# A change to a kernel

A Trainium2 kernel in raw Bass. Each change is traced through the code before it is run; then its result is given, and at the end why.

## The inputs

From the reference program:

~~~python
D_MODEL = 1024
BATCH = 1
SEQ = 512
DEPTH = 1
CTX_LEN = 256
GRID_W = 64
EPS = 1e-6
MIX_WIDTH = D_MODEL
GLA_WIDTH = MIX_WIDTH // 2
DIFF_WIDTH = MIX_WIDTH - GLA_WIDTH
GLA_HEADS = 4
GLA_DV = GLA_WIDTH // GLA_HEADS
GLA_DK = GLA_DV // 2
GLA_QK = GLA_HEADS * GLA_DK
GLA_GATE_RANK = 16
GLA_GATE_NORM = 16.0
GLA_CHUNK = 64
DIFF_HEADS = 4
DIFF_DV = DIFF_WIDTH // DIFF_HEADS
DIFF_DH = DIFF_DV // 2
ROPE_BASE = 10000.0
ROPE_AXIS_DIM = DIFF_DH // 2
Q_BLOCK = 128
FFN_HIDDEN = ((8 * D_MODEL // 3 + 255) // 256) * 256
IN_SIZES = (GLA_QK, GLA_QK, GLA_WIDTH, GLA_WIDTH, 2 * GLA_GATE_RANK, DIFF_WIDTH, DIFF_WIDTH, DIFF_WIDTH)
W_IN_COLS = sum(IN_SIZES)
POOL_WINDOWS = (2, 4, 8, 16)
N_POOL_GROUPS = len(POOL_WINDOWS)
POOL_GROUP_DIM = D_MODEL // 8
POOL_W = N_POOL_GROUPS * POOL_GROUP_DIM
FOX_HEADS = 8
FOX_HEAD_DIM = 64
FOX_W = FOX_HEADS * FOX_HEAD_DIM
OFF_POOL = 0
OFF_Q = OFF_POOL + POOL_W
OFF_K = OFF_Q + FOX_W
OFF_V = OFF_K + FOX_W
OFF_F = OFF_V + FOX_W
def setup_inputs(seed=0):
    out = dict(first_inputs(seed))
    for name, value in second_inputs(seed + 1).items():
        if name != "x":
            out[name + "_2"] = value
    return out
def setup_inputs(seed=0):
    import zlib
    import numpy as np
    out = dict(_drawn_inputs(seed))
    spreads = {}
    factors = {'b_mod': 3.4,
     'norm1_g': 7.922,
     'gla_gate_bias': 7.413,
     'gla_norm_g': 8.0,
     'diff_q_norm_g': 8.0,
     'diff_k_norm_g': 8.0,
     'diff_lambda_q': 7.992,
     'diff_lambda_k': 7.442,
     'diff_norm_g': 64.0,
     'norm2_g': 7.656,
     'conv_b_2': 64.0,
     'mix_pre_g_2': 8.0,
     'mix_post_g_2': 8.0,
     'b_forget_2': 4.08,
     'pool_scale_2': 8.0,
     'w_fox_br_2': 2.722,
     'xa_pre_g_2': 8.0,
     'xa_post_g_2': 26.093,
     'mem_g_2': 8.0,
     'ffn_pre_g_2': 8.0,
     'ffn_post_g_2': 28.455}
    for name, (base, spread) in spreads.items():
        noise = np.random.default_rng([zlib.crc32(name.encode()), seed]).standard_normal(out[name].shape)
        drawn = base * np.exp(spread * noise) if base else spread * noise
        out[name] = __import__('jax').numpy.asarray(drawn.astype(out[name].dtype))
    for name, factor in factors.items():
        out[name] = (out[name] * factor).astype(out[name].dtype)
    return out
~~~

## The kernel

This version passes the check below. Parts that the changes do not touch are left out, as marked.

~~~python
import itertools
import math
from collections import namedtuple
from contextlib import ExitStack
import numpy as np
import concourse.bass as bass
from concourse import mybir
F32 = mybir.dt.float32
F32R = mybir.dt.float32r
U8 = mybir.dt.uint8
ALU = mybir.AluOpType
ACT = mybir.ActivationFunctionType
AX = mybir.AxisListType
D = 1024
S = 512
# ... lines 16 to 26 left out
        ("b_forget_2", 1), ("lam_q", 2), ("lam_k", 2)]
VCOL = {}
_at = 0
for _n, _c in VECS:
# ... lines 31 to 37 stand in the diff
        plan.append((key, w, c0, cn, k0, nk, raw))
    def mt(key, w, c0, nk, cn=128):
        for k0 in range(0, nk, 8):
            add(key + (k0,), w, c0, cn, k0, min(8, nk - k0))
    def tok(key, w, c0):
        for k0 in range(0, 8, 2):
            add(key + (k0,), w, c0, 512, k0, 2)
    tok(("gv",), "w_in", 512)
    mt(("gd",), "w_in", 1536, 8, 32)
    for i in range(2):
        mt(("gk", i), "w_in", 256 + 128 * i, 8)
    tok(("dv",), "w_in", 2592)
    for i in range(4):
        mt(("dk", i), "w_in", 2080 + 128 * i, 8)
    for i in range(2):
        mt(("gq", i), "w_in", 128 * i, 8)
    for i in range(4):
        mt(("gr", i), "w_in", 1024 + 128 * i, 8)
    for i in range(4):
        mt(("dq", i), "w_in", 1568 + 128 * i, 8)
    for m in range(8):
        mt(("wo", m), "w_out", 128 * m, 8)
    for half in range(2):
        if half == 0:
            tok(("f1w",), "w_ffn_in", (0, FF))
        for j in range(11 * half + (0 if half else 2), 11 * half + 11):
            mt(("f1g", j), "w_ffn_in", 128 * j, 8)
            mt(("f1u", j), "w_ffn_in", FF + 128 * j, 8)
# ... lines 66 to 70 left out
    for i in range(4):
        mt(("zq", i), "w_in_2", 512 + 128 * i, 8)
        mt(("zk", i), "w_in_2", 1024 + 128 * i, 8)
    for i in range(4):
        mt(("zu", i), "w_in_2", 128 * i, 8)
    for m in range(8):
        mt(("gp", m), "w_in_2", 2056 + 128 * m, 8)
        if m == 0:
            add(("pw",), "pool_w_2", 0, 128, 0, 4)
        mt(("pb", m), "w_pool_br_2", 128 * m, 4)
    for m in range(8):
        mt(("gf", m), "w_in_2", 3080 + 128 * m, 8)
    for m in range(8):
        mt(("fb", m), "w_fox_br_2", 128 * m, 4)
    for m in range(8):
        mt(("mo", m), "w_mix_out_2", 128 * m, 8)
    for m in range(4):
        mt(("mk", m), "w_xkv_2", 128 * m, 8)
    tok(("mv",), "w_xkv_2", 512)
    tok(("xq",), "w_xq_2", 0)
    for m in range(8):
        mt(("xo", m), "w_xo_2", 128 * m, 4)
    for half in range(2):
        if half == 0:
            tok(("f2w",), "w_up_2", (0, FF))
        for j in range(11 * half + (0 if half else 2), 11 * half + 11):
            mt(("f2g", j), "w_up_2", 128 * j, 8)
            mt(("f2u", j), "w_up_2", FF + 128 * j, 8)
# ... lines 99 to 106 stand in the diff
        self.e = e
        self.met = {}
    def wait_ge(self, sem, value):
        if value > self.met.get(id(sem), 0):
            self.met[id(sem)] = value
            self.e.wait_ge(sem, value)
Sems = namedtuple("Sems", [
    "cc", "vec", "cm", "x", "const", "out",
    "hi", "lo_v", "lo_g", "used",
    "act", "dve",
# ... lines 117 to 123 stand in the diff
    "hnq", "hnt", "hnc", "hns", "hng", "hnv", "hno",
    "lsub", "lexp", "lmul", "lp", "lat", "hop", "hosq", "hov", "mg", "rsilu",
    "kqh", "kql", "fqh", "fql", "cbp", "cbs", "sc", "mx", "ng", "ex", "drec", "dnl", "dw", "fst", "pwv", "pwg",
    "tp", "ta", "pv", "dev", "dsq", "dft", "dfh", "dfl", "mixh", "mixl", "ofh", "ofl",
# ... lines 128 to 131 left out
class Order:
    def __init__(self, names):
        self.value = {n: i + 1 for i, n in enumerate(names)}
    def __getitem__(self, name):
        return self.value[name]
JOBS = (["ctx", "x"] + [f"dk{i}{p}" for i in range(4) for p in "xc"] + ["h0", "h1", "dq0", "dq1", "dq2", "dq3",
        "h2", "h3", "d0", "d1", "d2", "d3", "norm2", "mixpre", "mem", "mixpost", "xapre", "xapost", "ffnpre", "ffnpost"])
def build(nc, ap, out):
# ... lines 140 to 146 stand in the diff
            return ctx.enter_context(nc.semaphore(name))
        def place(name, shape, dt, at):
            with ExitStack() as own:
                own.enter_context(nc.sbuf_tensor(name + "_at", [128, at // 4], F32))
                return own.enter_context(nc.sbuf_tensor(name, [128] + list(shape), dt))
# ... lines 152 to 160 left out
        ident = fix("ident", [128])
        ones = fix("ones", [128])
        bones = fix("bones", [128])
# ... lines 164 to 169 left out
        gup = fix("gup", [512])
        modv = fix("modv", [48, 2])
        gsv = fix("gsv", [4, 8])
        small = fix("small", [64])
# ... lines 174 to 178 left out
        R = [fix(f"R{i}", [512]) for i in range(2)]
# ... lines 180 to 188 left out
        def work(name, shape, dt, kb):
            assert kb * KB + int(np.prod(shape)) * 4 <= WN, (name, kb, WN / KB)
            return place(name, shape, dt, W0 + int(kb * KB))
        def over_x(name, shape, kb):
            return place(name, shape, F32, XT0 + kb * KB)
        def bank(b, n=512, c=0):
            return pall[:, 512 * b + c:512 * b + c + n]
        def v(name, i=0, n=1):
            c = VCOL[name][0] + i
            return vec[:, c:c + n]
        def f(a):
            return a.bitcast(F32)
        def win(a):
# ... lines 202 to 215 stand in the diff
        hch = work("hch", [8, 256], F32R, 32)
        hcl = work("hcl", [8, 256], F32R, 40)
        Kd = work("Kd", [4, 768], F32, 48)
        Vd = work("Vd", [6, 512], F32, 60)
# ... lines 220 to 230 left out
        S_ = work("S_", [2, 2, 4, 128], F32, 40)
# ... lines 232 to 236 left out
        AT = work("AT", [2, 512], F32, 122)
        Kh = [work(f"Kh{i}", [768], F32R, a) for i, a in enumerate((94, 72))]
        Kl = [work(f"Kl{i}", [768], F32R, a + 3) for i, a in enumerate((94, 72))]
        Qh = [work(f"Qh{i}", [512], F32R, a + 6) for i, a in enumerate((94, 72))]
        Ql = [work(f"Ql{i}", [512], F32R, a + 8) for i, a in enumerate((94, 72))]
# ... lines 242 to 244 left out
        PT = [work(f"PT{i}", [6, 128], F32, a) for i, a in enumerate((88, 91, 44))]
        acc = work("acc", [512], F32, 124)
# ... lines 247 to 268 left out
        cb = [work(f"cb{i}", [512], F32, 118 + 2 * i) for i in range(2)] + [R[1], tmp[3]]
# ... lines 270 to 291 left out
        MT = [work(f"MT{i}", [2, 128], F32, 20 + i) for i in range(3)]
        h5h = work("h5h", [8, 512], F32R, 0)
        h5l = work("h5l", [8, 512], F32R, 16)
        ch = work("ch", [11, 512], F32R, 32)
        cl = work("cl", [11, 512], F32R, 54)
# ... lines 297 to 303 stand in the diff
        offs = [0]
        for (_, _, _, cn, _, nk, _) in plan:
            offs.append(offs[-1] + 128 * cn * nk)
        on_pool = {1, 2} | set(range(J[("dk", 2, 0)], J[("wo", 0, 0)] + 1))
        lo_count = [sum((i in on_pool) == (j in on_pool) for i in range(j + 1)) for j in range(len(plan))]
        def lo_done(j):
            return (s.lo_g if j in on_pool else s.lo_v), lo_count[j]
        def cols(j):
            return plan[j][3] * plan[j][5]
        NORMS = ([("A", i) for i in range(16)] + [("n2", i) for i in range(8)] + [("mixpre", i) for i in range(8)]
                 + [("mem", i) for i in range(8)] + [("xapre", i) for i in range(8)] + [("ffnpre", i) for i in range(8)])
        nt_at = Order(NORMS)
        by_pool = {(n, i) for n in ("mixpre", "xapre", "ffnpre") for i in range(1, 8, 2)}
        ml_at = Order([n for n in NORMS if n not in by_pool])
# ... lines 318 to 326 stand in the diff
                 ("gk", 1, 0): (15, 18), ("dv", 0): (18, 21), ("dv", 2): (21, 24), ("dv", 4): (24, 27),
                 ("dv", 6): (27, 32)}
        fills = []
        for half in range(2):
# ... lines 331 to 337 left out
        at = {n: i % 8 for i, n in enumerate(fills)}
# ... lines 339 to 342 left out
        for i, n in enumerate(p[:2] for p in parts if p[2] == 0):
# ... lines 344 to 348 left out
        at |= {n: i % 8 for i, n in enumerate(fills)}
        fills = [("xo", m) for m in range(8)] + ["xapost", "ffnpre"]
        for half in range(2):
# ... lines 352 to 356 left out
        at |= {n: i % 8 for i, n in enumerate(fills)}
# ... lines 358 to 376 left out
        def _(e):
            w = Waits(e)
            def load(j):
                if j >= 4:
                    w.wait_ge(*lo_done(j - 4))
                src = ap["weights"][offs[j]:offs[j + 1]].rearrange("(p n) -> p n", p=128)
                e.dma_start(raw[j % 4][:, 0:cols(j)], src).then_inc(s_raw[j % 4], 16)
# ... lines 384 to 390 stand in the diff
                if n == 8:
                    e.dma_start(xT[:, :, :], ap["x"]).then_inc(s.x, 16)
                if n == 12:
# ... lines 394 to 396 left out
            for dst, name in consts:
                e.dma_start(dst, ap[name]).then_inc(s.const, 16)
            for j in range(4, NU):
# ... lines 400 to 405 left out
        def _(e):
            w = Waits(e)
            a = itertools.count(1).__next__
            table = ["silu"]
            made = [0]
            def use_exp():
                if table[0] != "exp":
                    e.preload_act_table_set("natural_log_exp_and_others")
                    table[0] = "exp"
            def hi(upto):
                for j in range(made[0], min(upto + 1, NU)):
# ... lines 417 to 422 left out
            def root(name, m, n, dim):
# ... lines 424 to 426 left out
                w.wait_ge(s.p_sum, k)
                e.activation(r, m, ACT.Ln, bias=eps, scale=1.0 / dim).then_inc(s.act, 1)
# ... lines 429 to 433 left out
            def square_of(g, k, x):
                if k == 0:
                    e.activation(acc[:, :], x, ACT.Square).then_inc(s.sqa, 1)
                    return
# ... lines 438 to 451 stand in the diff
                elif q >= 4:
                    w.wait_ge(s.sqs, adds(q - 4))
                dst = tmp[q % 4] if q % 8 else first
                e.activation(dst[:, 0:n], src[:, q % 8, :], ACT.Square).then_inc(s.sq, 1)
            w.wait_ge(s.g_const, 1)
# ... lines 457 to 462 stand in the diff
                w.wait_ge(s.mt, nt_at["A", i])
                e.activation(dst, tmp[i % 4][:, 0:n], ACT.Identity, bias=modv[:, k, ctx_:ctx_ + 1]).then_inc(s.mh, 1)
                if i in (1, 3, 7):
                    hi(i // 3)
            def load_mods(i0, i1):
                for i in range(i0, min(i1, 32)):
                    w.wait_ge(s.md, i - 3)
                    e.dma_start(mraw[i % 4][:, :], ap["wmod"][16 + i]).then_inc(s_m[4 + i % 4], 16)
            def gate(i):
# ... lines 472 to 474 left out
                e.activation(G1[:, :], bank(2, 768), ACT.Identity, bias=v("gla_gate_bias", 2 * z + hp)).then_inc(s.g1, 1)
# ... lines 476 to 481 left out
                e.activation(G2[:, :], G2[:, :], ACT.Ln, bias=1.0).then_inc(s.gl, 1)
            w.wait_ge(s.mt, nt_at["A", 14])
# ... lines 484 to 494 left out
            e.activation(small[:, 4:6], bank(6, 2), ACT.Exp).then_inc(s.lam_a, 1)
# ... lines 496 to 510 left out
            w.wait_ge(s.g_const, 3)
# ... lines 512 to 526 left out
            def key_squares(i):
                b = 2 * (i % 2)
                used(("dk", i, 0))
                if i:
                    w.wait_ge(s.p_sum, job[f"dk{i - 1}x"])
                e.activation(tmp[0][:, :], bank(b), ACT.Square).then_inc(s.hnq, 1)
                if i:
                    w.wait_ge(s.p_sum, job[f"dk{i - 1}c"])
# ... lines 535 to 588 left out
            def query_square(i):
                used(("dq", i, 0))
                w.wait_ge(s.p_sum, job[f"dq{i - 1}" if i else "dk3x"])
# ... lines 592 to 612 left out
            e.activation(rS[:, :, :], rS[:, :, :], ACT.Silu).then_inc(s.rsilu, 1)
# ... lines 614 to 712 left out
            def split_norm(name, h_, bias=None):
                for k in range(8):
                    w.wait_ge(s.mt, nt_at[name, k])
                    if bias is None:
                        e.activation(h_[:, k, :], tmp[k % 4][:, :], ACT.Copy).then_inc(s.mh, 1)
                    else:
                        e.activation(h_[:, k, :], tmp[k % 4][:, :], ACT.Identity, bias=bias(k)).then_inc(s.mh, 1)
            split_norm("n2", h2h, lambda k: modv[:, 24 + k, 0:1])
            for half in range(2):
                for jj in range(11 * half, 11 * half + 11):
# ... lines 723 to 732 left out
                    e.activation(tmp[jj % 2][:, :], ffn_bank("f1w", ("f1g", "f1u"), 0, jj), ACT.Silu).then_inc(s.sil, 1)
# ... lines 734 to 759 left out
            e.activation(tmp[0][0:8, :], bank(at["zf"])[0:8, :], ACT.Identity, bias=v("b_forget_2")[0:8, :]).then_inc(s.zfb, 1)
# ... lines 761 to 766 left out
            e.activation(tmp[1][0:8, :], tmp[1][0:8, :], ACT.Ln, bias=1.0).then_inc(s.zfl, 1)
# ... lines 768 to 805 left out
            def fox_sums(h):
# ... lines 807 to 811 left out
                e.activation(cb[h % 4][:, :], bank(4 if h == 1 else 5), ACT.Copy).then_inc(s.cbs, 1)
# ... lines 813 to 825 left out
            for t in range(18):
# ... lines 827 to 831 left out
                if t < 16:
                    for i in (2 * t, 2 * t + 1):
# ... lines 834 to 838 left out
                        e.activation(p, p, ACT.Exp, bias=sd[:, c + 1:c + 2], accum_out=sd[:, c + 2:c + 3]).then_inc(s.ex, 1)
# ... lines 840 to 867 left out
            def mem_part(i):
                w.wait_ge(s.mt, nt_at["mem", i])
# ... lines 870 to 900 left out
            for k in range(8):
                w.wait_ge(s.mt, nt_at["xapre", k])
# ... lines 903 to 936 left out
            def conv(i, b, col):
# ... lines 938 to 941 left out
                e.activation(tmp[i % 4][:, :], b, ACT.Identity, bias=v("conv_b_2", col), scale=v("conv_w_2", 88 + col)).then_inc(s.ca, 1)
# ... lines 943 to 977 left out
        def _(e):
# ... lines 979 to 991 left out
            def newton(name, m, n, dim):
# ... lines 993 to 995 left out
                e.scalar_tensor_tensor(W[:, 0:n], m, EPS * dim, W[:, 0:n], ALU.add, ALU.mult).then_inc(s.rsum, 1)
# ... lines 997 to 1001 left out
            def add_square(g, k):
                if 1 <= k <= 6:
                    w.wait_ge(s.sqa, 8 * g + k + 1)
                    w.wait_ge(s.sqadd, 6 * g + k - 1)
                    e.tensor_tensor(acc[:, :], acc[:, :], tmp[(k - 1) % 3][:, :], ALU.add).then_inc(s.sqadd, 1)
            for q in range(16):
                if q % 8:
                    n, sum_ = (256, acc_c) if q < 8 else (512, acc)
                    w.wait_ge(s.sq, q + 1)
                    w.wait_ge(s.sqs, adds(q) - 1)
                    e.tensor_tensor(sum_[:, 0:n], sum_[:, 0:n], tmp[q % 4][:, 0:n], ALU.add).then_inc(s.sqs, 1)
# ... lines 1013 to 1023 stand in the diff
                                           ALU.mult).then_inc(s.dve, 1)
                d()
                w.wait_ge(s.dve, d())
            def first_norm(i):
# ... lines 1028 to 1030 left out
                w.wait_ge(s.p_sum, job["x"])
                e.scalar_tensor_tensor(tmp[i % 4][:, 0:n], (cmT if c else xT)[:, k, :], gsv[:, c, k:k + 1],
                                       inv("ctx" if c else "x", n), ALU.mult, ALU.mult).then_inc(s.mt, 1)
            def first_rest(i):
# ... lines 1035 to 1037 left out
                e.scalar_tensor_tensor((hcl if c else hxl)[:, k, :], tmp[i % 4][:, 0:n], modv[:, k, c:c + 1],
                                       f((hch if c else hxh)[:, k, :]), ALU.add, ALU.subtract).then_inc(s.ml, 1)
# ... lines 1040 to 1049 left out
            w.wait_ge(s.cb, 3)
            def dots2(key):
                for i in range(*DOTS2[key]):
                    w.wait_ge(s_m[4 + i % 4], 16 * (i // 4 + 2))
                    r = mraw[i % 4][:, :]
                    e.tensor_tensor_reduce(r, r, cbx[:, :], 1.0, 0.0, ALU.mult, ALU.add,
                                           accum_out=modv[:, 16 + i, 0:1]).then_inc(s.md, 1)
            def gate(i):
# ... lines 1058 to 1062 left out
                e.scalar_tensor_tensor(G2[:, :], G2[:, :], -0.0625, G1[:, :], ALU.mult, ALU.add).then_inc(s.dve, 1)
                w.wait_ge(s.dve, d())
                last = win(Fc[:, z, hp, :])[:, :, 127]
                if z == 0:
                    e.tensor_tensor_scan(Fc[:, 0, hp, :], rmask[:, :], G2[:, :], 0.0, ALU.mult, ALU.add).then_inc(s.dve, 1)
                    w.wait_ge(s.dve, d())
                    e.tensor_copy(totb[:, 0, hp, :], last).then_inc(s.tot, 1)
                else:
                    e.tensor_tensor(G1[:, 1:768], G2[:, 0:767], rmask[:, 1:768], ALU.mult).then_inc(s.dve, 1)
# ... lines 1072 to 1074 left out
                    e.tensor_tensor_scan(Fc[:, 1, hp, :], rmask[:, :], G1[:, :], 0.0, ALU.mult, ALU.add).then_inc(s.dve, 1)
                    w.wait_ge(s.dve, d())
                    e.tensor_tensor(totb[:, 1, hp, :], last, win(G2[:, :])[:, :, 127], ALU.add).then_inc(s.tot, 1)
# ... lines 1078 to 1080 left out
            e.tensor_tensor(small[:, 2:4], v("lam_q", 0, 2), v("lam_k", 0, 2), ALU.mult).then_inc(s.lam_v, 1)
            w.wait_ge(s.lam_a, 1)
            e.tensor_tensor(small[:, 6:7], small[:, 5:6], small[:, 4:5], ALU.subtract).then_inc(s.dve, 1)
            w.wait_ge(s.dve, d())
            e.tensor_scalar(small[:, 7:8], small[:, 6:7], -LAM_INIT, None, ALU.add).then_inc(s.lam_v, 1)
# ... lines 1086 to 1092 left out
            def key_gap(hp):
                w.wait_ge(s.md, 32)
# ... lines 1095 to 1128 left out
            def state(i):
# ... lines 1130 to 1135 left out
                for k in range(1, 5):
                    to = own if k == 1 else S_[:, z, hp, order[k + 1], :]
                    frm = own if k <= 2 else S_[:, z, hp, order[k], :]
                    add = bank(6, 128, 128 * k) if k < 4 else bank(7, 128)
                    w.wait_ge(s.stv, 5 * i + k)
                    e.scalar_tensor_tensor(to, frm, dect[:, z, hp, order[k]:order[k] + 1], add, ALU.mult,
                                           ALU.add).then_inc(s.stv, 1)
# ... lines 1143 to 1176 left out
            def level_scores(n):
                hp, lev = n // 8, n % 8
                for sub in range(2):
                    src, dst = win(bank(6 + sub)), win(AT[:, sub, :])
# ... lines 1181 to 1185 left out
                    else:
                        w.wait_ge(s.g_const, 3)
                        w.wait_ge(s.lat, 2 * (n - 1) + sub + 1)
                        m = lmask[:, lev - 1, :].unsqueeze(1).to_broadcast([128, 4, 128])
                        e.copy_predicated(dst, m, src).then_inc(s.lat, 1)
# ... lines 1191 to 1208 left out
            for n in range(16):
# ... lines 1210 to 1213 left out
                if n == 9:
                    out_norm(0)
                    w.wait_ge(s.const, CONST)
                    e.tensor_tensor(modv[:, 16:48, 0], modv[:, 16:48, 0], v("b_mod", 16, 32), ALU.add).then_inc(s.mod2, 1)
                    w.wait_ge(s.mod2, 1)
                    e.scalar_tensor_tensor(gsv[:, 2, :], modv[:, 32:40, 0], 1.0, v("norm2_g", 0, 8), ALU.add,
                                           ALU.mult).then_inc(s.mod2, 1)
# ... lines 1221 to 1259 left out
            for n in range(20):
# ... lines 1261 to 1264 left out
                if 1 <= n <= 16:
# ... lines 1266 to 1270 left out
                    e.scalar_tensor_tensor(e0[:, :], e0[:, :], sd[:, col + 3:col + 4], e1[:, :], ALU.mult,
                                           ALU.add).then_inc(s.dw, 1)
# ... lines 1273 to 1289 left out
            w.wait_ge(s.mod2, 2)
            for m in range(8):
                lo(J[("wo", m, 0)] + 2)
                used(("wo", m, 0))
                e.scalar_tensor_tensor(xT[:, m, :], bank(m % 6), modv[:, 16 + m, 0:1], xT[:, m, :], ALU.mult,
                                       ALU.add).then_inc(s.xw, 1)
# ... lines 1296 to 1298 left out
            def second_norm(k):
# ... lines 1300 to 1302 left out
                e.scalar_tensor_tensor(tmp[k % 4][:, :], xT[:, k, :], gsv[:, 2, k:k + 1], r, ALU.mult, ALU.mult).then_inc(s.mt, 1)
# ... lines 1304 to 1312 left out
            for half in range(2):
# ... lines 1314 to 1327 left out
                for m in range(8):
# ... lines 1329 to 1331 left out
                    e.scalar_tensor_tensor(xT[:, m, :], bank(at["f1d", half, m]), modv[:, 40 + m, 0:1], xT[:, m, :], ALU.mult,
                                           ALU.add).then_inc(s.xw, 1)
                    if half:
                        add_square(1, m)
            def pre_norm(name, gain, h_, l_, units=()):
                for k in range(9):
                    if k < 8:
# ... lines 1339 to 1341 left out
                        e.scalar_tensor_tensor(tmp[k % 4][:, :], xT[:, k, :], v(gain, k), r, ALU.mult, ALU.mult).then_inc(s.mt, 1)
# ... lines 1343 to 1361 left out
            e.tensor_tensor_scan(cT[0:8, :], tmp[0][0:8, :], tmp[0][0:8, :], 0.0, ALU.add, ALU.bypass).then_inc(s.idb, 1)
# ... lines 1363 to 1376 left out
            for i in range(4):
# ... lines 1378 to 1380 left out
                for j in range(i + 1):
# ... lines 1382 to 1384 left out
                    e.tensor_tensor(s_[:, g:512], cur[:, g:512], cur[:, 0:512 - g], ALU.add).then_inc(s.dve, 1)
# ... lines 1386 to 1464 left out
            for m in range(8):
# ... lines 1466 to 1469 left out
                for i in ((), (0,), (1,), (2,), (3,), (4,), (5, 6), (7,))[m]:
# ... lines 1471 to 1474 left out
                    e.scalar_tensor_tensor(t, memT[:, i, :], v("mem_g_2", i), r, ALU.mult, ALU.mult).then_inc(s.mt, 1)
                    w.wait_ge(s.mh, nt_at["mem", i])
                    e.tensor_tensor(MNl[:, i, :], t, f(MNh[:, i, :]), ALU.subtract).then_inc(s.ml, 1)
            def post(g, name, gain, mid=None):
                for k in range(8):
# ... lines 1480 to 1483 left out
                    if k % 3:
                        w.wait_ge(s.yn, post0[g] + k + 1)
                        e.tensor_tensor(xT[:, k, :], xT[:, k, :], y1[:, k, :], ALU.add).then_inc(s.xw, 1)
# ... lines 1487 to 1532 left out
            def conv(i, b, col):
                t = tmp[i % 4][:, :]
                w.wait_ge(s.ca, i + 1)
                e.scalar_tensor_tensor(t[:, 1:512], b[:, 0:511], v("conv_w_2", 44 + col), t[:, 1:512], ALU.mult,
                                       ALU.add).then_inc(s.dve, 1)
                w.wait_ge(s.dve, d())
                e.scalar_tensor_tensor(t[:, 2:512], b[:, 0:510], v("conv_w_2", col), t[:, 2:512], ALU.mult,
                                       ALU.add).then_inc(s.cv, 1)
            for half in range(2):
# ... lines 1542 to 1556 left out
                for m in range(8):
                    lo(J[("f2d", half, m, 8)] + 2)
                    if half:
                        used(("f2d", 1, m, 8))
                        w.wait_ge(s.y, 16 + m + 1)
                        e.tensor_tensor(y1[:, m, :], y1[:, m, :], bank(at["f2d", 1, m]), ALU.add).then_inc(s.yn, 1)
# ... lines 1563 to 1566 left out
        def _(e):
# ... lines 1568 to 1572 left out
            e.memset(eps, EPS).then_inc(s.g_const, 1)
            e.memset(ones[:, :], 1.0).then_inc(s.g_const, 1)
# ... lines 1575 to 1577 left out
            e.tensor_copy(lmask[:, :, :], lmf[:, :, :]).then_inc(s.g_const, 1)
            def rotated(i, dst):
# ... lines 1580 to 1583 left out
                e.tensor_tensor(dst, tmp[2][:, :], tmp[3][:, :], ALU.add).then_inc(s.hno, 1)
# ... lines 1585 to 1635 left out
            def add_y(g, y0):
                for k in range(0, 8, 3):
                    w.wait_ge(s.yn, y0 + k + 1)
                    e.tensor_tensor(xT[:, k, :], xT[:, k, :], y1[:, k, :], ALU.add).then_inc(s.xg, 1)
# ... lines 1640 to 1646 left out
            for m in range(8):
                w.wait_ge(s.mr, 8 + m + 1)
                e.tensor_tensor(merged[:, m, :], merged[:, m, :], tmp[m % 2][:, :], ALU.add).then_inc(s.gadd, 1)
# ... lines 1650 to 1660 left out
        def _(e):
            w = Waits(e)
            freed = {b: [] for b in range(8)}
            def fill(b):
                for sem_, value in freed[b]:
                    w.wait_ge(sem_, value)
# ... lines 1667 to 1670 left out
            def gemm(keys, outs, ready, nk=8, between=None):
                k = 0
                for key in keys:
                    j = J[key]
                    a, b = unit(j)
                    for kk in range(plan[j][5]):
                        ready(k)
                        for o_, xh, xl in outs:
                            e.matmul(o_, a[:, kk, :], xh(k), start=(k == 0), stop=False)
                            e.matmul(o_, a[:, kk, :], xl(k), start=False, stop=False)
                            mm = e.matmul(o_, b[:, kk, :], xh(k), start=False, stop=(k == nk - 1))
                        k += 1
                        if kk == plan[j][5] - 1:
                            mm.then_inc(s.used, 1)
                        if between and k == 4:
                            between()
            def wide(name, banks, xh, xl, ready):
                for k in range(8):
# ... lines 1689 to 1691 left out
                    for i, o_ in enumerate(banks):
# ... lines 1693 to 1697 left out
                        mm = e.matmul(bank(o_), b[:, k % 2, c], xh(k), start=False, stop=(k == 7))
                    if k % 2:
                        mm.then_inc(s.used, 1)
            def tokens(name, k, banks, xh, xl, ready):
                j = J[(name, k)]
                a, b = unit(j)
                for kk in range(2):
                    for i, o_ in enumerate(banks):
                        if k + kk == 0:
                            fill(o_)
                        ready(k + kk, i)
                        h_, l_ = xh(k + kk, i), xl(k + kk, i)
                        e.matmul(bank(o_), h_, a[:, kk, :], start=(k + kk == 0), stop=False)
# ... lines 1711 to 1739 stand in the diff
                w.wait_ge(s.ml, ml_at["A", 2 * k + (i > 3)])
            def rows(a, c):
                return lambda k, i: a[:, k, 128 * i:128 * i + 128] if i < 4 else c[:, k, 128 * i - 512:128 * i - 384]
            x_part = (lambda k: hxh[:, k, :], lambda k: hxl[:, k, :])
            c_part = (lambda k: hch[:, k, :], lambda k: hcl[:, k, :])
            def gate(i):
# ... lines 1746 to 1748 left out
                w.wait_ge(s.dn, 1)
                w.wait_ge(s.const, CONST)
                e.matmul(bank(2), gup[0:32, c:c + 128], down[0:32, 0:512], start=True, stop=True)
                e.matmul(bank(3, 256), gup[0:32, c:c + 128], down[0:32, 512:768], start=True, stop=True).then_inc(s.gp, 1)
# ... lines 1753 to 1760 stand in the diff
            fill(6)
            gemm([("gd", 0)], [(bank(6)[0:32, :],) + x_part, (bank(7, 256)[0:32, :],) + c_part], xc_ready)
            freed[6] = freed[7] = [(s.dn, 1)]
            for i in range(2):
# ... lines 1765 to 1772 left out
            for i, b in enumerate((4, 5, 6, 7, 0, 1)):
                freed[b] = [(s.vg, 6 + i + 1)]
            def turn_keys(i):
# ... lines 1776 to 1779 left out
                for k, win_ in enumerate(windows[z][:5]):
                    to = bank(6, 128, 128 * k) if k < 4 else bank(7, 128)
                    t = e.transpose(to, ktd[:, hp, 128 * win_:128 * win_ + 128], ident[:, :])
# ... lines 1783 to 1785 left out
            def key_sums(i):
# ... lines 1787 to 1789 left out
                e.matmul(bank(4), bones[:, :], tmp[0][:, :], start=True, stop=True).then_inc(s.p_sum, 1)
                w.wait_ge(s.hnq, 2 * i + 2)
                e.matmul(bank(5, 256), bones[:, :], tmp[1][:, 0:256], start=True, stop=True).then_inc(s.p_sum, 1)
                freed[4] = [(s.rsum, job[f"dk{i}x"])]
                freed[5] = [(s.rsum, job[f"dk{i}c"])]
            def state(i):
# ... lines 1796 to 1799 left out
                for k, win_ in enumerate(windows[z][:5]):
                    to = bank(6, 128, 128 * k) if k < 4 else bank(7, 128)
                    for sub in range(2):
                        h = 2 * hp + sub
                        mm = e.matmul(to[64 * sub:64 * sub + 64, :], ktok[z][:, k, hp, 64 * sub:64 * sub + 64],
                                      Vg[:, win_, 128 * h:128 * h + 128], start=True, stop=True)
                mm.then_inc(s.up, 1)
# ... lines 1807 to 1826 left out
            def level(n):
# ... lines 1828 to 1837 left out
                for k in range(4):
                    c = slice(128 * k, 128 * k + 128)
                    for sub in range(2):
                        p = slice(64 * sub, 64 * sub + 64)
                        mm = e.matmul(bank(6 + sub, 128, 128 * k), lh[p, c], rh[p, c], start=True, stop=True)
                        if k == 3:
                            mm.then_inc(s.lp, 1)
                for sub in range(2):
                    freed[6 + sub] = [(s.lat, 2 * n + sub + 1)]
            def head_out(h):
# ... lines 1848 to 1854 left out
                for k in range(4):
# ... lines 1856 to 1859 left out
                    mm = e.matmul(to, S_[p, 1, hp, k, :], qin[p, 1, hp, c], start=False, stop=True)
                mm.then_inc(s.hop, 1)
                freed[b] = [(s.hov, h + 1)]
            def sums(name, came, value, mat, src, b):
                fill(b)
                w.wait_ge(came, value)
                e.matmul(bank(b), mat[:, :], src[:, :], start=True, stop=True).then_inc(s.p_sum, 1)
# ... lines 1867 to 1901 left out
            for n in range(21):
# ... lines 1903 to 1913 left out
                if n < 16:
                    i, h, qt = diff_units[n]
                    qs = slice(128 * qt, 128 * qt + 128)
                    for c in (1, 0):
# ... lines 1918 to 1923 left out
                        for c0, c1 in ((0, 512), (512, 768)):
# ... lines 1925 to 1927 left out
                            mm = e.matmul(to, q1, Kh[h % 2][p, c0:c1], start=False, stop=True)
                        mm.then_inc(s.sc, 1)
                        freed[b] = freed[b + 1] = [(s.mx, 2 * n + 2 - c), (s.ex, 2 * n + 2 - c)]
                if 0 <= n - 4 < 16:
# ... lines 1932 to 1938 left out
                    for k in range(6):
                        mm = e.matmul(bank(b)[:, qs], Vd[:, k, 128 * h:128 * h + 128], PT[i % 3][:, k, :],
                                      start=(k == 0), stop=(k == 5))
                    mm.then_inc(s.pv, 1)
# ... lines 1943 to 1951 left out
            def square_sums(g, name, b):
# ... lines 1953 to 1956 left out
                e.matmul(bank(b), ones[:, :], tmp[3][:, :], start=False, stop=True).then_inc(s.p_sum, 1)
# ... lines 1958 to 2000 left out
            for i in range(4):
# ... lines 2002 to 2004 left out
                if i == 0:
# ... lines 2006 to 2008 left out
                    for qt in range(4):
                        mm = e.matmul(bank(b, 8, 8 * qt), cT[0:8, 128 * qt:128 * qt + 128], ident[0:8, 0:8], start=True, stop=True)
                    mm.then_inc(s.cbp, 1)
# ... lines 2012 to 2019 left out
            for i in range(4):
# ... lines 2021 to 2025 left out
                mm = e.matmul(bank(b), wl[:, i, :], plh[:, i, :], start=False, stop=True)
                mm.then_inc(s.used if i == 3 else s.pm, 1)
                freed[b] = [(s.pme, i + 1)]
            def part(g, m, k0):
# ... lines 2030 to 2034 left out
                for k in range(k0, k0 + 4):
# ... lines 2036 to 2039 left out
                    mm = e.matmul(bank(b), c[:, k, :], xh[:, k, :], start=False, stop=(k == nk - 1))
                if k0 + 4 == nk:
                    mm.then_inc(s.used, 1)
# ... lines 2043 to 2076 left out
            def fox_out(t):
# ... lines 2078 to 2083 left out
                for k in range(qt + 1):
                    for sub in range(2):
                        mm = e.matmul(bank(b)[64 * sub:64 * sub + 64, 128 * qt:128 * qt + 128],
                                      Vf[:, k, 64 * (h + sub):64 * (h + sub) + 64], FT[2 * (t % 2) + sub][:, k, :],
                                      start=(k == 0), stop=(k == qt))
                        if k == qt:
                            mm.then_inc(s.pv, 1)
# ... lines 2091 to 2113 left out
            def mem_sums(i0):
# ... lines 2115 to 2117 left out
                for i in (i0, i0 + 1):
                    w.wait_ge(s.sq, 16 + i + 1)
                    mm = e.matmul(bank(b, 256), ones[:, :], mtile[i % 2][:, :], start=(i == 0), stop=(i == 7))
# ... lines 2121 to 2150 left out
            def x_square_sums(g, name, b, mid=None):
                fill(b)
                for k in range(8):
                    w.wait_ge(s.sq, 24 + 8 * g + k + 1)
                    mm = e.matmul(bank(b), ones[:, :], tmp[k % 4][:, :], start=(k == 0), stop=(k == 7))
# ... lines 2156 to 2167 left out
            for n in range(20):
# ... lines 2169 to 2188 left out
                if 0 <= n - 4 < 16:
# ... lines 2190 to 2196 left out
                    for k in range(2):
                        mm = e.matmul(bank(b)[:, qs], Vm[:, k, 128 * h:128 * h + 128], MT[i % 3][:, k, :],
# ... lines 2199 to 2264 left out
def layouts(inp):
# ... lines 2266 to 2281 left out
    gup = np.zeros((32, 512), np.float32)
# ... lines 2283 to 2320 left out
~~~

## The check

Each version is built for the chip and then run in the instruction-level simulator with its race detector on. The run must end, and the outputs must be finite and agree with the reference within bounds. A version can fail by a data race, a semaphore race, a deadlock, NaN or inf, wrong values, a read of memory that it has not written, or a refusal by the build. The simulator fills memory that was never written with NaN and refuses most reads of bytes that still belong to an earlier tile. The race detector takes semaphore waits and drains, with what follows from them, as order. Queue order serves between TensorE's matmuls and transposes, except in the row-tile case below; on another engine it does not order a compute instruction's write after an earlier compute instruction's read, whatever the distance. It also counts as data races, when nothing orders them, two engines on one PSUM bank and 32-partition quadrant, reads included; two matmuls from different row tiles of one tiling mode into one bank and quadrant; and two Pool instructions in which different Q7 cores both read or both write the same 16 partitions, the cores being counted from each operand's start partition. A wait on an engine's compute instruction covers its earlier compute instructions. Most reads of SBUF or PSUM bytes last written under another tensor's name are refused, padding included.

## Change 1, to the kernel above

~~~diff
--- before.py
+++ after.py
@@ -31,7 +31,7 @@
     VCOL[_n] = (_at, _c)
     _at += _c
 NV = _at
-MODS = [8 * j + k for k in range(8) for j in (1, 0)]
+MODS = (2, 0, 3, 1)
 def weight_plan():
     plan = []
     def add(key, w, c0, cn, k0, nk, raw=False):
@@ -99,8 +99,8 @@
         for m in range(8):
             for k0, nk in ((0, 8), (8, 3)):
                 add(("f2d", half, m, k0), "w_down_2", 128 * m, 128, 11 * half + k0, nk)
-    for m in MODS:
-        mt(("mod", m), "w_mod", 128 * m, 8)
+    for c in MODS:
+        tok(("mod", c), "w_mod", 512 * c)
     return plan
 class Waits:
     def __init__(self, e):
@@ -117,7 +117,7 @@
     "p_sum", "root", "rsum", "rstd",
     "sq", "p_sq", "sqa", "sqadd",
     "mt", "mh", "ml", "mlg",
-    "g_const", "p_cb", "cb", "mdp", "mdv", "sqs", "md", "mod2",
+    "g_const", "p_cb", "cb", "mdp", "mdr", "mdt", "mdv", "sqs", "md", "mod2",
     "vg", "dn", "gq", "lam_v", "lam_p", "lam_a",
     "gp", "g1", "gl", "tot", "dec",
     "kds", "kde", "kdm", "kt", "ktk", "up", "stv", "qis", "qie", "qin",
@@ -140,7 +140,7 @@
     ctx = ExitStack()
     plan = weight_plan()
     J = {p[0]: j for j, p in enumerate(plan)}
-    NU = len(plan) - len(MODS)
+    NU = len(plan) - 4 * len(MODS)
     job = Order(JOBS)
     with ctx:
         def sem(name):
@@ -202,14 +202,15 @@
             return a.rearrange("p (w t) -> p w t", t=128)
         eps = small[:, 0:1]
         nlam = small[:, 7:8]
-        crow = work("crow", [2, 1024], F32, 88)
+        crow = work("crow", [1024], F32, 88)
+        mrow = [work(f"mrow{i}", [2, 512], F32, a) for i, a in enumerate((92, 100))]
         cols_c = small[:, 8:24].rearrange("p (k c) -> p k c", c=2)
         acc_c = work("acc_c", [256], F32, 104)
         cbx = work("cbx", [1024], F32, 106)
         lmf = work("lmf", [NLEV, 128], F32, 64)
         rmask = work("rmask", [768], F32, 117)
         cmT = work("cmT", [8, 256], F32, 48)
-        mod1 = [work(f"mod1_{i}", [8, 128], F32, a) for i, a in enumerate(list(range(0, 32, 4)) + [56, 60] + list(range(68, 88, 4)) + [96])]
+        mod1 = [work(f"mod1_{i}", [2, 512], F32, a) for i, a in enumerate(list(range(0, 32, 4)) + [56, 60] + list(range(68, 88, 4)) + [96])]
         mraw = [over_x(f"mraw{i}", [1024], 4 * i) for i in range(4)]
         hxh = work("hxh", [8, 512], F32R, 0)
         hxl = work("hxl", [8, 512], F32R, 16)
@@ -297,7 +298,7 @@
         s = Sems(*[sem("s_" + n) for n in Sems._fields])
         s_raw = [sem(f"s_raw{i}") for i in range(4)]
         s_m = [sem(f"s_m{i}") for i in range(14)]
-        consts = [(ident[:, :], "ident"), (bones[:, :], "bones"), (gup[0:32, :], "gup"), (rmask[:, :], "rmask"),
+        consts = [(bones[:, :], "bones"), (gup[0:32, :], "gup"), (rmask[:, :], "rmask"),
                   (lmf[:, :, :], "lmask"), (cost[:, :], "cost"), (sint[:, :], "sint"), (neg[:, :], "neg"),
                   (pinv[:, :, :], "pinv")]
         CONST = 16 * len(consts)
@@ -318,9 +319,8 @@
         mlg_at = Order([n for n in NORMS if n in by_pool])
         def norm_done(name, i):
             return (s.mlg, mlg_at[name, i]) if (name, i) in by_pool else (s.ml, ml_at[name, i])
-        def psum_mod(m, n=1):
-            a = bank(7 if m % 8 < 4 else 6, 32).rearrange("p (m c) -> p m c", c=2)
-            return a[:, m:m + n, :]
+        def psum_mod(half, t, n=1):
+            return bank(6 if half else 2, 16).rearrange("p (t c) -> p t c", c=2)[:, t:t + n, :]
         def adds(q):
             return 7 * (q // 8) + q % 8
         DOTS2 = {("gv", 2): (0, 3), ("gv", 4): (3, 6), ("gv", 6): (6, 9), ("gd", 0): (9, 12), ("gk", 0, 0): (12, 15),
@@ -384,7 +384,7 @@
             for n in range(16):
                 w.wait_ge(s.mdp, n - 13)
                 j = NU + n
-                src = ap["weights"][offs[j]:offs[j + 1]].rearrange("(p k c) -> p k c", p=128, c=128)
+                src = ap["weights"][offs[j]:offs[j + 1]].rearrange("(p k c) -> p k c", p=128, c=512)
                 e.dma_start(mod1[n][:, :, :], src).then_inc(s_m[n % 14], 16)
                 if n == 5:
                     e.dma_start(cmT[:, :, :], ap["ctx"]).then_inc(s.cm, 16)
@@ -438,14 +438,19 @@
                 if k > 3 and k < 7:
                     w.wait_ge(s.sqadd, 6 * g + k - 3)
                 e.activation(tmp[3 if k == 7 else (k - 1) % 3][:, :], x, ACT.Square).then_inc(s.sqa, 1)
-            e.dma_start(crow[0:1, :, :], ap["cc"]).then_inc(s.cc, 16)
+            e.dma_start(crow[0:2, :], ap["cc"].rearrange("o i k -> (o i) k")).then_inc(s.cc, 16)
+            e.dma_start(ident[:, :], ap["ident"]).then_inc(s.cc, 16)
             e.dma_start(vec[:, :], ap["vec"]).then_inc(s.vec, 16)
             w.wait_ge(s.p_cb, 1)
-            e.activation(small[:, 8:24], bank(6, 16), ACT.Silu).then_inc(s.cb, 1)
-            for j in range(2):
-                w.wait_ge(s.p_cb, 2 + j)
-                e.activation(cbx[:, 512 * j:512 * j + 512], bank(2 + j), ACT.Silu).then_inc(s.cb, 1)
+            e.activation(small[:, 8:24], bank(3, 16), ACT.Silu).then_inc(s.cb, 1)
+            def mod_rows(half):
+                for j in range(2):
+                    w.wait_ge(s.mdp, 8 * half + 4 * j + 4)
+                    b = 6 + j if half else j
+                    e.activation(mrow[half][0:2, j, :], bank(b)[0:2, :], ACT.Copy).then_inc(s.mdr, 1)
             for q in range(16):
+                if q == 8:
+                    mod_rows(0)
                 n, src, first = (256, cmT, acc_c) if q < 8 else (512, xT, acc)
                 if q % 8 == 0:
                     w.wait_ge(*((s.cm, 16) if q == 0 else (s.x, 16)))
@@ -457,6 +462,12 @@
             root("ctx", bank(4, 256), 256, D)
             root("x", bank(5), 512, D)
             for i in range(16):
+                if i == 4:
+                    mod_rows(1)
+                    for j in range(2):
+                        w.wait_ge(s.p_cb, 2 + j)
+                        e.activation(cbx[:, 512 * j:512 * j + 512], bank(j), ACT.Silu).then_inc(s.cb, 1)
+                        table[0] = "silu"
                 k, ctx_ = i // 2, i % 2
                 n = 256 if ctx_ else 512
                 dst = (hch if ctx_ else hxh)[:, k, :]
@@ -1013,11 +1024,11 @@
             newton("ctx", bank(4, 256), 256, D)
             newton("x", bank(5), 512, D)
             def first_mods(k):
-                w.wait_ge(s.mdp, 2 * k + 8)
+                w.wait_ge(s.mdt, k // 4 + 1)
                 w.wait_ge(s.vec, 16)
-                for m in (8 + k, k):
+                for j, m in enumerate((8 + k, k)):
                     bias = v("b_mod", m, 4).unsqueeze(2).to_broadcast([128, 4, 2])
-                    e.tensor_tensor(modv[:, m:m + 4, :], psum_mod(m, 4), bias, ALU.add).then_inc(s.mdv, 1)
+                    e.tensor_tensor(modv[:, m:m + 4, :], psum_mod(k // 4, 4 * j, 4), bias, ALU.add).then_inc(s.mdv, 1)
                 w.wait_ge(s.mdv, k // 2 + 2)
                 for c in range(2):
                     e.scalar_tensor_tensor(gsv[:, c, k:k + 4], modv[:, 8 + k:12 + k, c], 1.0, v("norm1_g", k, 4), ALU.add,
@@ -1711,29 +1722,41 @@
                         e.matmul(bank(o_), h_, b[:, kk, :], start=False, stop=False)
                         mm = e.matmul(bank(o_), l_, a[:, kk, :], start=False, stop=(k + kk == 7))
                 mm.then_inc(s.used, 1)
-            w.wait_ge(s.cc, 16)
-            w.wait_ge(s.g_const, 2)
+            w.wait_ge(s.cc, 32)
             for k in range(8):
-                for i in range(2):
-                    mm = e.matmul(bank(6, 1, 2 * k + i), crow[0:1, i, 128 * k:128 * k + 128], ones[0:1, 0:1], start=True, stop=True)
+                mm = e.transpose(bank(3, 2, 2 * k), crow[0:2, 128 * k:128 * k + 128], ident[0:2, 0:2])
             mm.then_inc(s.p_cb, 1)
+            freed[3] = [(s.cb, 1)]
+            def turn_mods(half):
+                w.wait_ge(s.mdr, 2 * half + 2)
+                for t in range(8):
+                    mm = e.transpose(psum_mod(half, t)[:, 0, :], mrow[half][0:2, t // 4, 128 * (t % 4):128 * (t % 4) + 128],
+                                     ident[0:2, 0:2])
+                mm.then_inc(s.mdt, 1)
+            def first_sums(b, size, value, sum_):
+                w.wait_ge(s.sqs, value)
+                e.matmul(bank(b, size), ones[:, :], sum_[:, 0:size], start=True, stop=True).then_inc(s.p_sum, 1)
+            w.wait_ge(s.cb, 1)
+            for n in range(16):
+                if n == 10:
+                    turn_mods(0)
+                    first_sums(4, 256, 7, acc_c)
+                if n == 13:
+                    first_sums(5, 512, 14, acc)
+                b = (0, 1, 6, 7)[n // 4]
+                w.wait_ge(s_m[n % 14], 16 * (n // 14 + 1))
+                for kk in range(2):
+                    k = 2 * (n % 4) + kk
+                    mm = e.matmul(bank(b)[0:2, :], cols_c[:, k, :], mod1[n][:, kk, :], start=(k == 0), stop=(k == 7))
+                mm.then_inc(s.mdp, 1)
             for j in range(2):
-                e.matmul(bank(2 + j), ones[0:1, :], crow[0:1, 0, 512 * j:512 * j + 512], start=True,
-                         stop=True).then_inc(s.p_cb, 1)
-            w.wait_ge(s.cb, 1)
-            for n, m in enumerate(MODS):
-                if n in (9, 13):
-                    b, size, value, sum_ = (4, 256, 7, acc_c) if n == 9 else (5, 512, 14, acc)
-                    w.wait_ge(s.sqs, value)
-                    e.matmul(bank(b, size), ones[:, :], sum_[:, 0:size], start=True, stop=True).then_inc(s.p_sum, 1)
-                w.wait_ge(s_m[n % 14], 16 * (n // 14 + 1))
-                for k in range(8):
-                    mm = e.matmul(psum_mod(m)[:, 0, :], mod1[n][:, k, :], cols_c[:, k, :], start=(k == 0), stop=(k == 7))
-                mm.then_inc(s.mdp, 1)
-            freed[2] = freed[3] = [(s.cb, 3)]
+                w.wait_ge(s.mdr, j + 1)
+                w.wait_ge(s.g_const, 2)
+                e.matmul(bank(j), ones[0:1, :], crow[0:1, 512 * j:512 * j + 512], start=True, stop=True).then_inc(s.p_cb, 1)
+                freed[j] = [(s.cb, 2 + j)]
+            freed[2] = [(s.mdv, 2)]
             freed[4] = [(s.rsum, job["ctx"])]
             freed[5] = [(s.rsum, job["x"])]
-            freed[6] = freed[7] = [(s.mdv, 4)]
             def x_ready(k):
                 w.wait_ge(s.ml, ml_at["A", 2 * k])
             def xc_ready(k, i=5):
@@ -1753,8 +1776,13 @@
                 freed[2] = freed[3] = [(s.g1, i + 1)]
             for k in range(0, 8, 2):
                 tokens("gv", k, range(6), rows(hxh, hch), rows(hxl, hcl), xc_ready)
+                if k == 0:
+                    turn_mods(1)
+                    freed[6] = [(s.mdv, 4)]
+                    freed[7] = [(s.mdr, 4)]
             for b in range(6):
                 freed[b] = [(s.vg, b + 1)]
+            fill(6)
             w.wait_ge(s.lam_v, 1)
             e.matmul(bank(6, 2), ones[:, :], small[:, 2:4], start=True, stop=True).then_inc(s.lam_p, 1)
             freed[6] = [(s.lam_a, 1)]
~~~

### Trace

1. Hunks in order.
- `MODS = (2, 0, 3, 1)` with `tok(("mod", c), "w_mod", 512 * c)`: four column groups of 512, each in four units of two k rows.
- `Sems` gains `mdr` and `mdt`. `NU` subtracts `4 * len(MODS)`.
- `crow` becomes [1024] at 88 KB. `mrow` appears at 92 and 100 KB. `mod1` tiles become [2, 512].
- `ident` leaves `consts`, so `CONST` drops by 16.
- `psum_mod` now names bank 2 or bank 6.
- The unit DMA is rearranged with c=512.
- ACT: `crow` and `ident` DMAs both on `s.cc`, Silu from bank 3, `mod_rows` at q == 8 and i == 4, and `cbx` moved to i == 4.
- DVE: `first_mods` waits `mdt`.
- PE: transposes of `crow`, `turn_mods`, `first_sums`, row matmuls, late `cbx` matmuls, the `g_const` wait moved, new `freed` entries, and `fill(6)`.

2. Plan and DMA sizes. Four groups times k0 = 0, 2, 4, 6 give 16 units, and `NU` subtracts 16. Each unit holds 128*512*2 elements, that is 1024 per partition, or 4 KiB. `mod1[n]` is [2, 512], also 4 KiB. n=0 is group 2 with k 0,1; n=7 is group 0 with k 6,7; n=15 is group 1 with k 6,7. The PE uses `k = 2 * (n % 4) + kk`, which agrees. The host packing lies in left-out lines.

3. Does the work space overlap? `crow` 88-92, `mrow[0]` 92-96, `mod1[15]` 96-100, `mrow[1]` 100-104, `acc_c` 104-105, `cbx` 106-110. The printed buffers of this phase are disjoint. Some names are left out.

4. `s.cc`: two DMAs add 16 each and the PE waits 32, so both have landed in full. `crow[0:2, :]` receives [2, 1024]. `e.transpose(bank(3, 2, 2 * k), crow[0:2, ...], ident[0:2, 0:2])` has a K=2 operand and a [128, 2] output, giving column 2k+i, which is the (k c) order of `cols_c`. The operands start at partition 0, so they are legal.

5. Index mapping. Half 0 has group 2 in bank 0 (m 8..11) and group 0 in bank 1 (m 0..3). `turn_mods(0)` writes t 0..3 from `mrow[0][.., 0, ..]` and t 4..7 from row slot 1. `first_mods(0)` takes j=0 for m=8 and j=1 for m=0. Half 1 gives 12..15 and 4..7. The values are right.

6. Semaphores of the rows. `mdp` rises once per n, to 16. `mod_rows` waits 4, 8, 12, 16. At `mdp` 4 ACT reads bank 0 while the PE fills bank 1. At 8 it reads bank 1 while the PE fills bank 6. At 12 it reads bank 6 while the PE fills bank 7. There is no shared bank. `turn_mods(1)` waits `mdr` 4, after which bank 6 has been read. `w.wait_ge(s.mdp, n - 13)` gives 1 and 2 for n = 14 and 15, after the PE consumed `s_m[0]` and `s_m[1]`.

7. Can it deadlock? At n == 10 the PE waits `mdr` 2 and then `sqs` 7. ACT gives squares q 0..7 first, then rows at `mdp` 4 and 8, so this moves. At n == 13 it waits `sqs` 14, from q 8..15, needing xT, issued at DMA n == 8. After the loop, bank 0 is released by `cb` 2, which ACT makes at i == 4 following norms 0..3. `tokens("gv", 0)` needs `ml` through A 3, and then `turn_mods(1)` feeds `first_mods(4)`. That holds if DVE calls `first_mods(4)` after `first_rest(3)`; the calling lines are left out.

8. PSUM releases. Bank 2 is freed by `mdv` 2, the two reads of `first_mods(0)`. Bank 3 is freed by `cb` 1. Bank 6 is freed by `mdv` 4, and the new `fill(6)` stands before the lambda matmul. Bank 7 was last read by `mod_rows(1)`, and `turn_mods(1)` already waited `mdr` 4 on the PE. These close.

9. Reuse of `mod1` by `hxh` and `hxl` (0-32 KB, n 0..7). The ACT write waits `mt`, DVE behind it waited `mdt` 1, and that comes from a PE instruction after n = 9. It is ordered.

10. The moved wait. Before, `w.wait_ge(s.g_const, 2)` stood ahead of all PE work. The Pool lines are `e.memset(eps, EPS).then_inc(s.g_const, 1)` and `e.memset(ones[:, :], 1.0).then_inc(s.g_const, 1)`. Now the wait stands inside `for j in range(2)` after the n loop. Which PE instruction reads `ones` sooner? The transposes read `crow` and `ident`. The mod matmuls read `cols_c` and `mod1`. But `first_sums` does `e.matmul(bank(b, size), ones[:, :], sum_[:, 0:size], ...)` at n == 10 and n == 13, with only `w.wait_ge(s.sqs, value)` inside.

11. Does any other chain carry the Pool memset to n == 10? The PE has waited on:
- `s.cc` 32, from DMAs ACT issues with no prior wait shown;
- `s.cb` 1, from ACT behind `p_cb`;
- `s_m[n]`, from loads that wait only on `mdp` in the printed lines;
- `mdr` 2, from ACT behind `mdp`;
- `sqs` 7, from DVE adds that wait `sq` and `sqs`.

ACT's square loop waits `cm`, `x`, `sqs` and `mdp`. Its first `w.wait_ge(s.g_const, 1)` follows the q loop, and value 1 covers only `eps`. DVE's printed lines before the adds wait on nothing from Pool; a few setup lines there are left out. So nothing printed orders the Pool write of `ones` before the PE read. The Trainium skill says engines run independently and synchronise only through semaphores. Actual timing probably has the memset done long before, so the values would be right, but between two engines the race detector takes only waits and drains, with what follows from them, as order.

12. The ACT table. After the roots the exp set is active, and Silu then needs another. `table[0] = "silu"` makes the next `use_exp` preload again. The skill page on activation LUTs says a back-end pass places a load before an activation that needs one. No fault follows.

13. Weighing. Layout, values, bank sharing and `freed` chains hold in the printed code. The `first_mods(4)` placement is a lesser doubt. The unordered pair is the Pool memset of `ones` against the PE read in `first_sums(4, 256, 7, acc_c)` at n == 10, present on every schedule unless an unseen setup line waits. The forecast is a data race in SBUF on `ones`.

Verdict before the run: it fails with a data race (chance of passing: 12 in 100).

### Result

The version failed with a data race.

~~~text
RaceCondition: Single-core race (core 0)
READ(ones) without proper synchronization with prior op WRITE(ones) which is Pool instruction #6, but this READ is only synchronized with Pool instructions through #4.
Prior Instruction I-5849 :  PL Memset out=[dt.float32@ones_set:[[128, 128], [1, 128]]] mode=Const constant=1065353216  update:S[s_g_const]++1
Current Instruction I-6140 :  PE Matmult wait:S[s_sqs]>=7 out=[dt.float32@pall_set+2048:[[4096, 128], [1, 256]]] in=[dt.float32@acc_c_set:[[256, 128], [1, 256]], dt.float32@ones_set:[[128, 128], [1, 128]]] start_tensor_calc=True stop_tensor_calc=True tile_size=(128, 128) tile_position=(0, 0)  update:S[s_p_sum]++1
~~~

## Trying a fix

Steps 10 and 11 found this fault: Pool instruction #6 is the memset of `ones`, whose increment makes `s.g_const` 2, and I-6140 is `first_sums(4, 256, 7, acc_c)`, waiting only for `s_sqs` 7. A wait inside `first_sums` precedes its read there, the one at n == 13, and the later `cbx` matmuls.

~~~diff
--- before.py
+++ after.py
@@ -1735,4 +1735,5 @@
                 mm.then_inc(s.mdt, 1)
             def first_sums(b, size, value, sum_):
+                w.wait_ge(s.g_const, 2)
                 w.wait_ge(s.sqs, value)
                 e.matmul(bank(b, size), ones[:, :], sum_[:, 0:size], start=True, stop=True).then_inc(s.p_sum, 1)
~~~

The PE now waits for `s.g_const` 2 before its first read of `ones`, and `Waits` drops the repeated waits at n == 13 and in the `cbx` loop. Pool raises the count without needing the PE in any printed line, so no cycle is expected. The remaining risk is a second fault hidden by the first, in `first_mods(4)` placement, in the reuse of banks 0 to 7, or in a reader of `ident` that relied on `CONST`. Chance of passing: 80 in 100.

The patched version passed the check.

The run confirms that the wait inside `first_sums` closes the race and that no later fault showed; the patched version was not run on a chip. It cures the fault and keeps the change: the transposes and the first ten mod units still run without waiting for the memset of `ones`. The wait left in the `cbx` loop is now redundant. One wait before the n loop would serve too, but the first ten mod units would then wait for the memset; only the transposes of `crow` would stay free of it.

## Why change 1 failed

The rule that decides is in the check: a semaphore wait or a drain, with what follows from it, has to order the Pool write of `ones` before the PE read. Before the change, `w.wait_ge(s.g_const, 2)` stood ahead of the PE's `crow` matmuls and its unit loop, so it covered the square sums inside that loop as well.

On a chip nothing holds the PE back either; the Trainium skill's architecture page says engines synchronise only through semaphores and calls unsynced access a real hazard. A late memset would give wrong sums, though the preceding DMAs and matmuls make that unlikely (not run).

The trace in hindsight. Steps 10 and 11 decided it, and they hold. Step 11 rested partly on left-out DVE setup lines, and step 7 on the unprinted calling place of `first_mods(4)`. The message settles the first: no order reached the memset of `ones`. The pass of the patched version, which keeps that calling place, settles the deadlock doubt as far as the simulator goes. Host packing, left open in step 2, is settled by the same pass, since the outputs agreed with the reference.

To carry over. When a wait on a constant's initialisation is moved later on an engine, list every instruction of that engine between the old and new place that reads the constant, including those inside helper functions such as `first_sums`, and check that another wait, with what follows from it, still orders each of those reads after the initialisation.
